# A change to a kernel

A Trainium2 kernel in raw Bass. Each change is traced through the code before it is run; then its result is given, and at the end why.

## The inputs

From the reference program:

~~~python
D_MODEL = 1024
BATCH = 1
SEQ = 2048
DEPTH = 1
HEAD_DIM = 64
ROPE_THETA = 10000.0
RMS_EPS = 1e-6
NEG_INF = -1e30
DIL_PAIRS = ((128, 1), (512, 4), (2048, 16))
DIL_HEADS = 4
DIL_TOTAL_HEADS = len(DIL_PAIRS) * DIL_HEADS
DIL_W = DIL_TOTAL_HEADS * HEAD_DIM
DIL_BLOCK = 64
SWA_Q_HEADS = 8
SWA_KV_HEADS = 2
SWA_WINDOW = 128
SWA_BLOCK = 128
SWA_QW = SWA_Q_HEADS * HEAD_DIM
SWA_KVW = SWA_KV_HEADS * HEAD_DIM
N_BRANCHES = 2
IN_SPLITS = tuple(int(v) for v in np.cumsum([DIL_W, DIL_W, DIL_W, SWA_QW, SWA_KVW, SWA_KVW, D_MODEL]))
IN_WIDTH = 3 * DIL_W + SWA_QW + 2 * SWA_KVW + N_BRANCHES * D_MODEL
MOE_GROUPS = 4
EXPERTS_PER_GROUP = 8
N_EXPERTS = MOE_GROUPS * EXPERTS_PER_GROUP
TOP_K = 2
D_EXPERT = 512
MOE_BLOCK = 128
N_MOD = 6
kernel_name = 'hybrid_dilated_swa_hmoe_adaln_encoder'
_drawn_inputs = setup_inputs
def setup_inputs(seed: int = 0) -> dict:
    key = jax.random.key(seed)
    ks = jax.random.split(key, 20)
    f32 = jnp.float32
    nrm = lambda k, shape, fan: jax.random.normal(k, shape, f32) * (fan ** -0.5)
    L, D = DEPTH, D_MODEL
    return {
        'x': jax.random.normal(ks[0], (BATCH, SEQ, D), f32),
        'c': jax.random.normal(ks[1], (BATCH, D), f32),
        'positions': jnp.broadcast_to(jnp.arange(SEQ, dtype=jnp.int32), (BATCH, SEQ)),
        'w_ada': nrm(ks[2], (L, D, N_MOD * D), D),
        'b_ada': 0.02 * jax.random.normal(ks[3], (L, N_MOD * D), f32),
        'g_mix': 1.0 + 0.05 * jax.random.normal(ks[4], (L, D), f32),
        'w_in': nrm(ks[5], (L, D, IN_WIDTH), D),
        'sink_logits': jax.random.normal(ks[6], (L, SWA_Q_HEADS), f32),
        'w_branch_a': nrm(ks[7], (L, DIL_HEADS * HEAD_DIM, D), DIL_HEADS * HEAD_DIM),
        'w_branch_b': nrm(ks[8], (L, SWA_QW, D), SWA_QW),
        'w_out': nrm(ks[9], (L, D, D), D),
        'g_ffn': 1.0 + 0.05 * jax.random.normal(ks[10], (L, D), f32),
        'w_group': nrm(ks[11], (L, D, MOE_GROUPS), D),
        'b_group': 0.01 * jax.random.normal(ks[12], (L, MOE_GROUPS), f32),
        'w_route': nrm(ks[13], (L, D, N_EXPERTS), D),
        'b_route': 0.01 * jax.random.normal(ks[14], (L, N_EXPERTS), f32),
        'w_expert_gate': nrm(ks[15], (L, N_EXPERTS, D, D_EXPERT), D),
        'w_expert_up': nrm(ks[16], (L, N_EXPERTS, D, D_EXPERT), D),
        'w_expert_down': nrm(ks[17], (L, N_EXPERTS, D_EXPERT, D), D_EXPERT),
        'g_final': 1.0 + 0.05 * jax.random.normal(ks[18], (D,), f32),
    }
def setup_inputs(seed=0):
    import zlib
    import numpy as np
    out = dict(_drawn_inputs(seed))
    spreads = {}
    factors = {'sink_logits': 8.0, 'b_group': 3.189, 'b_route': 3.824}
    for name, (base, spread) in spreads.items():
        noise = np.random.default_rng([zlib.crc32(name.encode()), seed]).standard_normal(out[name].shape)
        drawn = base * np.exp(spread * noise) if base else spread * noise
        out[name] = __import__('jax').numpy.asarray(drawn.astype(out[name].dtype))
    for name, factor in factors.items():
        out[name] = (out[name] * factor).astype(out[name].dtype)
    return out
~~~

## The kernel

This version passes the check below. Parts that the changes do not touch are left out, as marked.

~~~python
import numpy as np
import concourse.bass as bass
from concourse import mybir
from contextlib import ExitStack
F32 = mybir.dt.float32
F32R = mybir.dt.float32r
BF16 = mybir.dt.bfloat16
F16 = mybir.dt.float16
I32 = mybir.dt.int32
ALU = mybir.AluOpType
ACT = mybir.ActivationFunctionType
AX = mybir.AxisListType
ds = bass.ds
P = 128
SEQ = 2048
D = 1024
KD = D // P
TT = SEQ // P
HD = 64
HALF = HD // 2
DILATIONS = (1, 4, 16)
DIL_HEADS = 4
SWA_HEADS = 8
# ... lines 24 to 28 left out
E = 32
GROUPS = 4
PER_GROUP = E // GROUPS
DE = 512
KE = DE // P
BLK = 128
MAX_BLOCKS = SEQ * 2 // BLK + E
CHUNK = 512
PAD_ROWS = P
ROUND = 4
# ... lines 39 to 52 left out
PIECE = PASS_COLS // 2
SWA_T0 = 3 * TILES_PER_GROUP
STEPS = 4 * TILES_PER_GROUP
STAT = HD + 2
OUT_K = 6
GATE_COLS = KD * 2 * P + OUT_K * P
CHUNKS = SEQ // CHUNK
# ... lines 60 to 62 left out
class Chain:
    def __init__(self, eng, sem):
        self.eng, self.sem, self.n = eng, sem, 0
    def __call__(self, ins):
        ins.then_inc(self.sem, 1)
# ... lines 68 to 82 left out
def body(nc, A, out, ctx, debug):
# ... lines 84 to 87 left out
    o_swa = dram("o_swa", [SEQ, SWA_HEADS * HD])
    rows_d = dram("mod_rows", [N_MOD, D])
    oT_d = dram("oT_d", [P, OUT_K, SEQ])
# ... lines 91 to 94 left out
    class Plan:
        def __init__(self, at):
            self.at = at
        def __call__(self, name, shape, dt=F32):
            size = int(np.prod(shape[1:])) * {F32: 4, F32R: 4, I32: 4, BF16: 2, F16: 2}[dt]
            t = nc.alloc_sbuf_tensor_at("sb_" + name, shape, dt, offset=self.at)
            self.at += (size + 31) // 32 * 32
            return t
# ... lines 103 to 105 left out
    ident = keep("ident", [P, P])
# ... lines 107 to 161 left out
    assert m0.at <= top_start, (m0.at, top_start)
    m4 = Plan(after_hT)
    hT_lo = Plan(after_hT - KD * SEQ * 4)("hT_lo", [P, KD, SEQ], F32R)
# ... lines 165 to 170 left out
    after_weights = m4.at
    o_hi = [m4(f"o_hi{c}", [P, OUT_K, CHUNK], F32R) for c in range(2)]
    same_place = Plan(m4.at)
    o_in = [same_place(f"o_in{c}", [P, OUT_K, CHUNK]) for c in range(2)]
# ... lines 175 to 189 stand in the diff
    scatter_idx = tables("scatter_idx", [P, MAX_BLOCKS + 1], I32)
    gather_idx = tables("gather_idx", [P, MAX_BLOCKS + 1], I32)
    expert_of = tables("expert_of", [1, MAX_BLOCKS + 1], I32)
    ends = tables("ends", [1, E], I32)
    m5 = Plan(tables.at)
    logits = m5("logits", [P, TT, GROUPS + E])
    wo_raw = [m5(f"wo_raw{c}", [P, D]) for c in range(4)]
    wo_hi = m5("wo_hi", [P, KD, D], F32R)
    wo_lo = m5("wo_lo", [P, KD, D], F32R)
    gt1b = m5("gt1b", [P, D])
    A2b = m5("A2b", [P, D])
    B2b = m5("B2b", [P, D])
# ... lines 202 to 204 left out
    x_in = [m5(f"x_in{c}", [P, D]) for c in range(2)]
    x1 = [m5(f"x1{c}", [P, D]) for c in range(2)]
# ... lines 207 to 209 left out
    zero_rows = m5("zero_rows", [PAD_ROWS // 2, D])
# ... lines 211 to 256 left out
    m8 = Plan(tables.at)
    xg = m8("xg", [P, D])
    x_hiT = m8("x_hiT", [P, KD, P], F32R)
    x_loT = m8("x_loT", [P, KD, P], F32R)
    hg = m8("hg", [P, DE])
    h_hiT = m8("h_hiT", [P, KE, P], F32R)
    h_loT = m8("h_loT", [P, KE, P], F32R)
    y_sb = m8("y_sb", [P, D])
    gi = m8("gi", [P, 1], I32)
    si = m8("si", [P, 1], I32)
    dn_hi = m8("dn_hi", [P, KE, D], F32R)
# ... lines 268 to 286 stand in the diff
    O_ps = ctx.enter_context(nc.psum_tensor("O_ps", [P, 512], F32))
    PS = [bank[0], bank[1], bank[2], S_ps[:, 0, :], S_ps[:, 1, :], E_ps[:, 0, :], E_ps[:, 1, :], O_ps]
    sems = {}
    def sem(name):
        if name not in sems:
            sems[name] = ctx.enter_context(nc.semaphore(name))
        return sems[name]
# ... lines 294 to 357 left out
    def _(sp):
# ... lines 359 to 361 left out
        def ada_half(n):
            j, h = n // 2, n % 2
            wait(sp, sem("mod_mm"), n - 3)
            sp.dma_start(wada[n % 4][:], wv[:, h * (KD // 2):(h + 1) * (KD // 2), j * CHUNK:(j + 1) * CHUNK]).then_inc(sem(f"slot_in{n % 4}"), 16)
# ... lines 366 to 376 left out
        for j in range(MOD_CHUNKS):
            for h in range(2):
                ada_half(2 * j + h)
            if j == 0:
# ... lines 381 to 387 left out
                sp.dma_start(sink_bc[:], A["sink_logits"][0:1, :].broadcast_to([P, SWA_HEADS])).then_inc(sem("pos_in"), 16)
# ... lines 389 to 402 left out
        def step(T, c, gs, loads):
            g = gs[4]
            if g is not None:
# ... lines 406 to 408 left out
                for u in units(g):
# ... lines 410 to 415 left out
                    else:
                        dst = o_swa[ds(tok, P), ds(s * 256 + u * 128, 128)].rearrange("p (h m) -> p h m", h=2)
# ... lines 418 to 426 left out
        def gate_piece(tile, j, last_use):
            wait(sp, sem("g_lo_ready"), last_use)
            cols = slice(j * (GATE_COLS // 2), (j + 1) * (GATE_COLS // 2))
            sp.dma_start(g_raw[j][:], gv[ds(tile, 1), :, cols].rearrange("a p m -> (a p) m")).then_inc(sem(f"g_in{j}"), 16)
# ... lines 431 to 454 stand in the diff
            with sp.Fori(0, KD // 2) as i:
                for c in range(2):
# ... lines 457 to 461 left out
        branch_inputs(0, 0)
        chunk_loops(sp, chunk)
# ... lines 464 to 479 stand in the diff
                sp.wait_ge(sem("zero_rows"), 1)
                sp.dma_start(h2_d[SEQ:SEQ + PAD_ROWS // 2, :], zero_rows[:]).then_inc(sem("pads_out"), 16)
        def tile_out(t, c):
            sp.wait_ge(sem("h2_ready"), t + 1)
            sp.dma_start(x1_d[ds(t * P, P), :], x1[c][:]).then_inc(sem(f"x1_out{c}"), 16)
            sp.dma_start(h2_d[ds(t * P, P), :], h2[c][:]).then_inc(sem(f"x1_out{c}"), 16)
# ... lines 486 to 493 stand in the diff
            sp.wait_ge(sem(f"x1_out{c}"), 32 * (TT // 2))
        sp.wait_ge(sem("pads_out"), 16)
        sp.sem_inc(sem("h2_stored"), 1)
        sp.wait_ge(sem("logits_ready"), TT)
        sp.dma_start(r_bias[:], A["b_rt"][0:1, :].broadcast_to([P, GROUPS + E])).then_inc(sem("rows_in"), 16)
# ... lines 499 to 509 left out
        def expert_in(e):
            for j in range(PIECES):
# ... lines 512 to 515 left out
                elif j < RING - KE:
                    sp.wait_ge(sem("gu_lo_ready"), KD * e + RING + j + 1)
                else:
                    sp.wait_ge(sem("dn_lo_ready"), KE * e - RING + j + 1)
# ... lines 520 to 523 left out
        expert_in(0)
        with sp.Fori(1, E - 1) as e:
            expert_in(e)
# ... lines 527 to 553 stand in the diff
        last_round(1, True)
        with sp.Fori(2, TT // ROUND - 1) as q:
            last_round(q, True)
# ... lines 557 to 562 left out
    def _(pool):
        ch = Chain(pool, sem("pool_chain"))
        ch(nc.gpsimd.memset(ident[:], 0.0))
        ch(nc.gpsimd.memset(ones_row[:], 1.0))
        ch.join()
        nc.gpsimd.affine_select(out=ident[:], in_=ident[:], compare_op=ALU.not_equal, fill=1.0, base=0,
# ... lines 569 to 592 left out
        def lower_piece(n, c):
            pool.wait_ge(sem("w_hi_ready"), n + 1)
            k = weight_row(n)
            cols = slice(c * PIECE, (c + 1) * PIECE)
            raw = w_raw[c][:].rearrange("p (a m) -> p a m", a=1)
            nc.gpsimd.tensor_tensor(w_lo[:, ds(k, 1), cols], raw, w_hi[:, ds(k, 1), cols].bitcast(F32), ALU.subtract).then_inc(sem("w_lo_ready"), 1)
# ... lines 599 to 619 left out
        def lower_gate(n, c):
                for j in range(2):
                    pool.wait_ge(sem("g_hi_ready"), 2 * n + j + 1)
                    cols = slice(j * (GATE_COLS // 2), (j + 1) * (GATE_COLS // 2))
                    nc.gpsimd.tensor_tensor(g_lo[c][:, cols], g_raw[j][:], g_hi[c][:, cols].bitcast(F32), ALU.subtract).then_inc(sem("g_lo_ready"), 1)
        lower_gate(0, 0)
# ... lines 626 to 632 stand in the diff
                pool.wait_ge(sem("m_hi_ready"), 2 * i + c + 1)
                nc.gpsimd.tensor_tensor(m_lo[c][:], m_in[c][:], m_hi[c][:].bitcast(F32), ALU.subtract).then_inc(sem("m_lo_ready"), 1)
        pool.wait_ge(sem("logits_ready"), TT)
# ... lines 636 to 650 left out
        def gather_block(g):
            nc.gpsimd.tensor_copy(gi[:], gather_idx[:, ds(g, 1)]).then_inc(sem("gi_ready"), 1)
            pool.wait_ge(sem("gi_ready"), g + 1)
            pool.sem_inc(sem("row_dmas"), 1)
            nc.gpsimd.indirect_dma_start(xg[:], None, h2_d, bass.IndirectOffsetOnAxis(ap=gi[:, 0:1], axis=0)).then_inc(sem("xg_in"), 16)
        def scatter_block(g):
# ... lines 657 to 659 left out
            pool.sem_inc(sem("row_dmas"), 1)
            nc.gpsimd.indirect_dma_start(y_d, bass.IndirectOffsetOnAxis(ap=si[:, 0:1], axis=0), y_sb[:], None).then_inc(sem("y_out"), 16)
        pool.sem_inc(sem("y_free"), 1)
# ... lines 663 to 665 left out
        with pool.Fori(1, total) as g:
# ... lines 667 to 670 left out
            pool.sem_inc(sem("y_free"), 1)
        scatter_block(total - 1)
        pool.wait_ge(sem("y_out"), 16 * total)
        pool.sem_inc(sem("experts_done"), 1)
    @block.scalar
    def _(act):
        act.wait_ge(sem("c_in"), 16)
        nc.scalar.activation(c_sil[:], c_col[:], ACT.Silu).then_inc(sem("c_silu"), 1)
        def raise_tile(T, c, g):
            tok = first_token(g, tile_of(T))
            nc.scalar.activation(h_hi[c][:], hT[:, :, ds(tok, P, step=dilation(g))], ACT.Copy).then_inc(sem("h_hi_ready"), 1)
        def raise_piece(n, c):
# ... lines 683 to 685 left out
            nc.scalar.activation(w_hi[:, ds(k, 1), c * PIECE:(c + 1) * PIECE], raw, ACT.Copy).then_inc(sem("w_hi_ready"), 1)
# ... lines 687 to 694 left out
        def scale_row(t):
            act.wait_ge(sem("rstd"), t // ROUND + 1)
            wait(act, sem("xT_done"), t - 1)
            nc.scalar.activation(xn[t % 2][:], x_round[t // ROUND % 2][:, t % ROUND, :], ACT.Copy, scale=rstd1[:, t % ROUND:t % ROUND + 1]).then_inc(sem("xn_ready"), 1)
# ... lines 699 to 726 left out
        def step(T, c, gs, loads):
# ... lines 728 to 732 left out
            def probs_T(u):
# ... lines 734 to 739 left out
                nc.scalar.activation(eT[:, :, 0:w], src, ACT.Copy).then_inc(sem("eT_ready"), 1)
# ... lines 741 to 761 left out
        def raise_gate(n, c):
            act.wait_ge(sem("gates_done"), n + 1)
            for j in range(2):
                act.wait_ge(sem(f"g_in{j}"), 16 * (n + 1))
                cols = slice(j * (GATE_COLS // 2), (j + 1) * (GATE_COLS // 2))
                nc.scalar.activation(g_hi[c][:, cols], g_raw[j][:], ACT.Copy).then_inc(sem("g_hi_ready"), 1)
        def raise_chunk(q, k, cc):
# ... lines 769 to 786 stand in the diff
            with act.Fori(0, KD // 2) as i:
                for c in range(2):
                    n = KD * q + 2 * i + c
                    raise_gate(n + 1, 1 - c)
                    act.wait_ge(sem("gates_done"), n + 3)
                    for j in range(2):
                        last = nc.scalar.activation(sig[:, j, :], PS[4 * c + j][:], ACT.Sigmoid)
                    last.then_inc(sem("sig_ready"), 1)
                    if more:
                        raise_chunk(q + 1, 2 * i + c, 1 - cc)
                    act.wait_ge(sem("merged"), n + 1)
                    act.dma_start(mT_d[:, ds(2 * i + c, 1), ds(q * CHUNK, CHUNK)], mg[c][:].rearrange("p (a s) -> p a s", a=1)).then_inc(sem(f"mT_out{c}"), 16)
        for c in range(2):
            act.sem_inc(sem(f"mT_out{c}"), 16)
        chunk_loops(act, gate_chunk)
# ... lines 802 to 809 stand in the diff
            nc.scalar.activation(m_hi[c][:], m_in[c][:], ACT.Copy).then_inc(sem("m_hi_ready"), 1)
        def norm_tile(t, c):
            act.wait_ge(sem("x1_ready"), t + 1)
# ... lines 813 to 815 left out
        def evict_tile(t):
            act.wait_ge(sem("h2T_done"), t + 1)
            for j in range(2):
# ... lines 819 to 825 stand in the diff
        high_tile(2, 0, 1)
        evict_tile(0)
        norm_tile(1, 1)
# ... lines 829 to 835 left out
        with act.Fori(1, TT // 2 - 1) as i:
# ... lines 837 to 842 left out
        def gate_up_high(e, k, slot, count):
            act.wait_ge(sem(f"ring_in{slot}"), count)
            nc.scalar.activation(gu[:, ds(gu_row(e, 0, k), 1), :], w_in[slot][:].rearrange("p (a n) -> p a n", a=1), ACT.Copy).then_inc(sem("gu_hi_ready"), 1)
# ... lines 846 to 849 left out
        def down_high(g, e, extra=0):
            wait(act, sem("down_done"), g)
            for k in range(KE):
                slot = (KD + k) % RING
                act.wait_ge(sem(f"ring_in{slot}"), ring_count(e, KD + k) - extra)
                nc.scalar.activation(dn_hi[:, k, :], w_in[slot][:], ACT.Copy).then_inc(sem("dn_hi_ready"), 1)
# ... lines 856 to 868 left out
        def block(g):
            act.wait_ge(sem("gu_done"), g + 1)
            wait(act, sem("hT_done"), g)
            nc.scalar.activation(hg[:], PS[0][:], ACT.Silu).then_inc(sem("silu_done"), 1)
# ... lines 873 to 876 left out
            nc.scalar.activation(h_hiT[:], PS[6][:].rearrange("p (k s) -> p k s", k=KE), ACT.Copy).then_inc(sem("hT_high"), 1)
# ... lines 878 to 880 left out
        act.sem_inc(sem("y_ready"), 1)
# ... lines 882 to 900 left out
        def weigh(q, r):
            t = ROUND * q + r
            act.wait_ge(sem(f"slot_in{r}"), 16 * (MOD_LOADS + OUT_LOADS) + 32 * (q + 1))
            wait(act, sem(f"out_stored{r}"), 16 * q)
            act.sem_inc(sem("last_waits"), 1)
            w0 = pair_w[:, ds(t, 1), 0:1].rearrange("p a b -> p (a b)")
            nc.scalar.activation(acc_row(t), yp[r][:, 0, :], ACT.Copy, scale=w0).then_inc(sem("first_weighed"), 1)
# ... lines 908 to 910 left out
        def last_round(q, more):
            for r in range(ROUND):
# ... lines 913 to 921 left out
                act.sem_inc(sem("last_waits"), 1)
# ... lines 923 to 930 left out
    def _(dve):
        ch = Chain(dve, sem("dve_chain"))
        link = lambda ins: (ch(ins), ch.join())
        def take_row(j):
# ... lines 935 to 942 left out
            if n in (1, 4):
                dve.wait_ge(sem("g_in"), 32 if n == 1 else 48)
                half = gain[:, (j % 2) * CHUNK:(j % 2 + 1) * CHUNK]
                nc.vector.scalar_tensor_tensor(mod_row[j % 4][:], src, 1.0, half, ALU.add, ALU.mult).then_inc(sem("mod_row"), 1)
            else:
                nc.vector.tensor_copy(mod_row[j % 4][:], src).then_inc(sem("mod_row"), 1)
        def row_stats(q):
            dve.wait_ge(sem("sumsq"), ROUND * (q + 1))
            nc.vector.tensor_scalar(ms1[:], ssq1[:], 1.0 / D, EPS, ALU.mult, ALU.add).then_inc(sem("meansq"), 1)
# ... lines 952 to 978 left out
        nc.vector.tensor_scalar(turn[:], turn[:], -1.0, float(np.pi / 2), ALU.mult, ALU.add).then_inc(sem("reduced"), 1)
# ... lines 980 to 991 left out
        def rotary(S, g):
# ... lines 993 to 1003 left out
            nc.vector.tensor_tensor(tmp4[:, :, HALF:HD], r4[:, :, 0:HALF], sin_b, ALU.mult).then_inc(sem("rot_parts"), 1)
            dve.wait_ge(sem("rot_parts"), S + 1)
            nc.vector.tensor_tensor(qk_rot[:, 0:nh * HD], qk_rot[:, 0:nh * HD], qk_tmp[:, 0:nh * HD], ALU.add).then_inc(sem("rot_done"), 1)
        def step(T, c, gs, loads):
# ... lines 1008 to 1025 left out
            for u in (0, 1):
                if g2 is not None and u in units(g2):
# ... lines 1028 to 1038 left out
                    nc.vector.tensor_tensor(e, src, m, ALU.add).then_inc(sem("masked"), 1)
# ... lines 1040 to 1043 left out
                    nc.vector.tensor_reduce(mx[:], e, AX.X, ALU.max).then_inc(sem("maxed"), 1)
                    dve.wait_ge(sem("maxed"), n + 1)
                    wait(dve, sem(f"o_out{c}{u}"), 8 * (S - c) if u == 0 else 8 * (S - c) - 8 * SWA_T0)
                    negm = o_row[c][u][:, :, HD:HD + 1].rearrange("p h a -> p (h a)")
                    if g2 < 3:
                        nc.vector.tensor_scalar(negm, mx[:], -SCALE, None, ALU.mult).then_inc(sem("max_ready"), 1)
                    else:
                        head = ((S // TT) % 2) * 4 + 2 * u
                        nc.vector.scalar_tensor_tensor(negm, mx[:], -SCALE, nsink[:, ds(head, 2)], ALU.mult, ALU.min).then_inc(sem("nm_step"), 1)
                        dve.wait_ge(sem("nm_step"), n - SWA_T0 + 1)
                        nc.vector.tensor_tensor(snk[c][u][:], negm, sink_bc[:, ds(head, 2)], ALU.add).then_inc(sem("max_ready"), 1)
                if g3 is not None and u in units(g3):
# ... lines 1056 to 1062 left out
                    else:
                        den = row[:, :, HD + 1:HD + 2].rearrange("p h a -> p (h a)")
                        nc.vector.tensor_tensor(rden[:], den, esk[1 - c][u][:], ALU.add).then_inc(sem("den_step"), 1)
# ... lines 1066 to 1068 left out
                        rb = rden[:].rearrange("p (h a) -> p h a", a=1).broadcast_to([P, 2, HD])
                        nc.vector.tensor_tensor(row[:, :, 0:HD], src, rb, ALU.mult).then_inc(sem("o_done"), 1)
            if gs[1] == 3 and g2 != 3:
                rotary(T, 3)
        schedule(dve, step)
        def lower_chunk(q, k, cc):
# ... lines 1075 to 1108 stand in the diff
            nc.vector.tensor_tensor(o_lo[cc][:], o_in[cc][:], o_hi[cc][:].bitcast(F32), ALU.subtract).then_inc(sem("o_lo_ready"), 1)
            with dve.Fori(0, KD // 2) as i:
                for c in range(2):
                    n = KD * q + 2 * i + c
                    dve.wait_ge(sem("sig_ready"), n + 1)
                    dve.wait_ge(sem(f"mT_out{c}"), 16 * ((KD // 2) * q + i + 1))
                    nc.vector.tensor_tensor(sig[:, 0, :], sig[:, 0, :], PS[4 * c + 2][:], ALU.mult)
                    nc.vector.tensor_tensor(sig[:, 1, :], sig[:, 1, :], PS[4 * c + 3][:], ALU.mult).then_inc(sem("gated"), 1)
                    dve.wait_ge(sem("gated"), n + 3)
                    nc.vector.tensor_tensor(mg[c][:], sig[:, 0, :], sig[:, 1, :], ALU.add).then_inc(sem("merged"), 1)
                    if more:
                        lower_chunk(q + 1, 2 * i + c, 1 - cc)
        chunk_loops(dve, gate_chunk)
        for k in range(KD):
            dve.wait_ge(sem("wo_hi_ready"), k + 1)
            nc.vector.tensor_tensor(wo_lo[:, k, :], wo_raw[k % 4][:], wo_hi[:, k, :].bitcast(F32), ALU.subtract).then_inc(sem("wo_lo_ready"), 1)
        dve.wait_ge(sem("rows_in"), 64)
        def residual(t, c, i):
            dve.wait_ge(sem("y_done"), t + 1)
            wait(dve, sem(f"x1_out{c}"), 32 * i)
            for j in range(2):
                last = nc.vector.tensor_tensor(x1[c][:, j * 512:(j + 1) * 512], PS[2 * c + j][:], gt1b[:, j * 512:(j + 1) * 512], ALU.mult)
# ... lines 1131 to 1133 left out
            nc.vector.tensor_tensor(x1[c][:], x1[c][:], x_in[c][:], ALU.add).then_inc(sem("x1_ready"), 1)
            dve.wait_ge(sem("sumsq"), 1 * TT + t + 1)
            nc.vector.tensor_scalar(st2[:, 1:2], st2[:, 0:1], 1.0 / D, EPS, ALU.mult, ALU.add).then_inc(sem("meansq"), 1)
# ... lines 1137 to 1139 left out
            nc.vector.scalar_tensor_tensor(h2[c][:], x1[c][:], st2[:, 3:4], A2b[:], ALU.mult, ALU.mult).then_inc(sem("h2_scaled"), 1)
            dve.wait_ge(sem("h2_scaled"), t + 1)
            nc.vector.tensor_tensor(h2[c][:], h2[c][:], B2b[:], ALU.add).then_inc(sem("h2_ready"), 1)
        def take_logits(t):
            dve.wait_ge(sem("logits_done"), t + 1)
# ... lines 1145 to 1155 stand in the diff
        dve.wait_ge(sem("dve_chain"), ch.n)
        rb = r_bias[:].rearrange("p (a n) -> p a n", a=1).broadcast_to([P, TT, GROUPS + E])
        link(nc.vector.tensor_tensor(logits[:], logits[:], rb, ALU.add))
        gl = logits[:, :, 0:GROUPS]
        def wide(ap, n):
            return ap[:].broadcast_to([P, TT, n])
        def first_best(vals, n, best, eq, idx, oh_out):
            link(nc.vector.tensor_reduce(best[:].rearrange("p t a -> p (t a)"), vals, AX.X, ALU.max))
            link(nc.vector.tensor_tensor(eq[:], vals, wide(best, n), ALU.is_equal))
            link(nc.vector.scalar_tensor_tensor(eq[:], eq[:], -float(n), iota_e[:, :, 0:n], ALU.mult, ALU.add))
            link(nc.vector.tensor_reduce(idx[:].rearrange("p t a -> p (t a)"), eq[:], AX.X, ALU.min))
# ... lines 1167 to 1169 left out
        link(nc.vector.tensor_scalar(gsel[:], gsel[:], -NEG, NEG, ALU.mult, ALU.add))
        pen = gsel[:].rearrange("p t (g a) -> p (t g) a", a=1).broadcast_to([P, TT * GROUPS, PER_GROUP])
# ... lines 1172 to 1178 left out
        nc.vector.tensor_tensor(both[:], oh[0][:], oh[1][:], ALU.add).then_inc(sem("both_ready"), 1)
# ... lines 1180 to 1229 left out
        dve.sem_inc(sem("tables_ready"), 1)
# ... lines 1231 to 1237 left out
        def down_low(e):
            for k in range(KE):
                dve.wait_ge(sem("dn_hi_ready"), KE * e + k + 1)
                nc.vector.tensor_tensor(dn_lo[:, k, :], w_in[(KD + k) % RING][:], dn_hi[:, k, :].bitcast(F32), ALU.subtract).then_inc(sem("dn_lo_ready"), 1)
# ... lines 1242 to 1246 left out
        def block(g):
            dve.wait_ge(sem("silu_done"), g + 1)
            nc.vector.tensor_tensor(hg[:], hg[:], PS[1][:], ALU.mult).then_inc(sem("h_ready"), 1)
            rows_low(g + 1)
            dve.wait_ge(sem("hT_high"), g + 1)
            nc.vector.tensor_tensor(h_loT[:], PS[6][:].rearrange("p (k s) -> p k s", k=KE), h_hiT[:].bitcast(F32), ALU.subtract).then_inc(sem("hT_ready"), 1)
# ... lines 1253 to 1270 left out
        def total_row(q, r):
            t = ROUND * q + r
            steps_done = [0]
            def link3(ins):
                steps_done[0] += 1
                ins.then_inc(sem("last_step"), 1)
# ... lines 1277 to 1282 left out
            nc.vector.tensor_tensor(row, row, xl[r][:], ALU.add).then_inc(sem("acc_ready"), 1)
        def means(q):
            dve.wait_ge(sem("sumsq"), 2 * TT + ROUND * (q + 1))
            nc.vector.tensor_scalar(ms3[:], ssq3[:], 1.0 / D, EPS, ALU.mult, ALU.add).then_inc(sem("meansq"), 1)
# ... lines 1287 to 1290 left out
        def finish(t, r):
            nc.vector.scalar_tensor_tensor(acc_row(t), acc_row(t), rstd3[:, r:r + 1], gfb[:], ALU.mult, ALU.mult).then_inc(sem("out_ready"), 1)
# ... lines 1293 to 1315 left out
    def _(pe):
        pe.wait_ge(sem("ident_ready"), 1)
        pe.wait_ge(sem("c_silu"), 1)
        def mod_chunk(j):
            wait(pe, sem("mod_row"), j - 1)
            out_row = bank[j % 2][0:1, :]
            for k in range(KD):
                n = 2 * j + k // (KD // 2)
                if k % (KD // 2) == 0:
                    pe.wait_ge(sem(f"slot_in{n % 4}"), 16 * (n // 4 + 1))
# ... lines 1326 to 1330 left out
            nc.tensor.matmul(out_row, ident[0:MOD_CHUNKS, j:j + 1], bias_rows[:], start=False, stop=True).then_inc(sem("mod_mm"), 1)
# ... lines 1332 to 1416 left out
                            last = nc.tensor.matmul(O_ps[:, h * HD:(h + 1) * HD].rearrange("p (a m) -> p a m", a=1), eT[:, h, j * P:(j + 1) * P], v,
                                                    start=(j == 0), stop=(j == nj - 1))
                    last.then_inc(sem("pv_done"), 1)
# ... lines 1420 to 1437 stand in the diff
                    n = KD * q + 2 * i + c
                    pe.wait_ge(sem("x_lo_ready"), KD * (q + 1))
# ... lines 1440 to 1448 left out
                    jobs += [(3, k, off + k * P, k == 2, k == OUT_K - 1, o_k) for k in range(2, OUT_K)]
                    for dst, k, col, first, last_k, xs in jobs:
                        if dst == 2 and k == 0:
                            pe.wait_ge(sem("o_lo_ready"), q + 1)
                        for a, (w, x) in enumerate(parts(gw, xs(k))):
                            last = nc.tensor.matmul(PS[4 * c + dst][:].rearrange("p (a n) -> p a n", a=1), w[:, col:col + P], x,
# ... lines 1455 to 1457 left out
        def out_tile(t, c, halves):
            for j in halves:
                for k in range(KD):
                    if isinstance(t, int) and t == 0 and j == 0:
                        pe.wait_ge(sem("wo_lo_ready"), k + 1)
                    for a, (x, w) in enumerate(((m_hi, wo_hi), (m_hi, wo_lo), (m_lo, wo_hi))):
                        last = nc.tensor.matmul(PS[2 * c + j][:], x[c][:, k, :], w[:, k, j * 512:(j + 1) * 512],
                                                start=(k == 0 and a == 0), stop=(k == KD - 1 and a == 2))
            if halves[-1] == 1:
                last.then_inc(sem("y_done"), 1)
        def turn_tile(t, c):
            pe.wait_ge(sem("h2_ready"), t + 1)
            wait(pe, sem("h2T_ready"), t)
            for k in range(KD):
                last = nc.tensor.transpose(PS[4 + k // 4][:, (k % 4) * P:(k % 4 + 1) * P], h2[c][:, k * P:(k + 1) * P], ident[:])
            last.then_inc(sem("h2T_done"), 1)
        def route_tile(t):
            pe.wait_ge(sem("h2T_ready"), t + 1)
            wait(pe, sem("logits_ready"), t)
            for k in range(KD):
                last = nc.tensor.matmul(PS[6][:, 0:GROUPS + E], h2T[:, k, :], w_rt[:, k, :], start=(k == 0), stop=(k == KD - 1))
            last.then_inc(sem("logits_done"), 1)
        pe.wait_ge(sem("rows_in"), 64)
# ... lines 1481 to 1499 stand in the diff
        M = both[:].rearrange("p t e -> p (t e)")
        nc.tensor.matmul(PS[0][:, 0:TT * E], tri[:], M, start=True, stop=False)
        for back in range(1, TT):
            nc.tensor.matmul(PS[0][:, back * E:TT * E], all_ones[:], M[:, 0:(TT - back) * E], start=False, stop=(back == TT - 1))
        for t in range(TT):
            last = nc.tensor.matmul(PS[1][:, 0:E], all_ones[:], M[:, t * E:(t + 1) * E], start=(t == 0), stop=(t == TT - 1))
        last.then_inc(sem("ranks_done"), 1)
        pe.sem_inc(sem("oh_free"), 2)
        def place(t):
            for k in range(2):
                pe.wait_ge(sem("oh_ready"), 2 * t + k + 1)
                edge = isinstance(t, int)
                nc.tensor.matmul(PS[2][:, 0:2 * MAX_BLOCKS], lane_oh[k][:], blk_oh[k][:].rearrange("p a b -> p (a b)"),
                                 start=(edge and t == 0 and k == 0), stop=(edge and t == TT - 1 and k == 1)).then_inc(sem("oh_free"), 1)
        place(0)
        with pe.Fori(1, TT - 1) as t:
# ... lines 1516 to 1535 left out
        def down(g, e):
            pe.wait_ge(sem("hT_ready"), g + 1)
            pe.wait_ge(sem("dn_lo_ready"), KE * (e + 1))
# ... lines 1539 to 1595 left out
~~~

## The check

Each version is built for the chip and then run in the instruction-level simulator with its race detector on. The run must end, and the outputs must be finite and agree with the reference within bounds. A version can fail by a data race, a semaphore race, a deadlock, NaN or inf, wrong values, a read of memory that it has not written, or a refusal by the build. The simulator fills memory that was never written with NaN and refuses most reads of bytes that still belong to an earlier tile.

## Change 1, to the kernel above

~~~diff
--- before.py
+++ after.py
@@ -175,15 +175,15 @@
     o_lo = [m4(f"o_lo{c}", [P, OUT_K, CHUNK], F32R) for c in range(2)]
     assert m4.at <= nc.sbuf_usable_end, m4.at
     m3 = Plan(after_weights)
-    od = [m3(f"od{c}", [P, 3, DIL_HEADS * STAT]) for c in range(2)]
-    ob = [m3(f"ob{c}", [P, SWA_HEADS * HD]) for c in range(2)]
-    wsum = m3("wsum", [P, 3, DIL_HEADS * HD])
-    oa = m3("oa", [P, DIL_HEADS * HD])
-    oT = [m3(f"oT{c}", [P, OUT_K, P]) for c in range(2)]
-    nmin = m3("nmin", [P, DIL_HEADS])
-    wg = m3("wg", [P, 3, DIL_HEADS])
-    wden = m3("wden", [P, 3, DIL_HEADS])
-    dsum = m3("dsum", [P, DIL_HEADS])
+    od = [m3(f"od{c}", [P, 2, 3, DIL_HEADS * STAT]) for c in range(2)]
+    ob = [m3(f"ob{c}", [P, 2, SWA_HEADS * HD]) for c in range(2)]
+    wsum = m3("wsum", [P, 2, 3, DIL_HEADS * HD])
+    oa = m3("oa", [P, 2, DIL_HEADS * HD])
+    oT = [m3(f"oT{c}", [P, OUT_K, 2 * P]) for c in range(2)]
+    nmin = m3("nmin", [P, 2, DIL_HEADS])
+    wg = m3("wg", [P, 2, 3, DIL_HEADS])
+    wden = m3("wden", [P, 2, 3, DIL_HEADS])
+    dsum = m3("dsum", [P, 2, DIL_HEADS])
     assert m3.at <= nc.sbuf_usable_end, m3.at
     tables = Plan(after_hT - KD * SEQ * 4)
     pair_w = tables("pair_w", [P, TT, 2])
@@ -268,19 +268,22 @@
     dn_lo = m8("dn_lo", [P, KE, D], F32R)
     gu = m8("gu", [P, 4 * KD, 2 * DE], F32R)
     assert m8.at - 2 * KD * 2 * DE * 4 >= m6.at
+    ring_at = m8.at
     w_in = [m8(f"w_in{s}", [P, 2 * DE]) for s in range(RING)]
     assert m8.at <= nc.sbuf_usable_end, (m8.at, nc.sbuf_usable_end)
     m9 = Plan(tables.at)
     yp = [m9(f"yp{r}", [P, 2, D]) for r in range(ROUND)]
-    xl = [m9(f"xl{r}", [P, D]) for r in range(ROUND)]
     acc = m9("acc", [P, 2 * ROUND, D])
     sq3 = m9("sq3", [P, D])
-    gt2b = m9("gt2b", [P, D])
-    gfb = m9("gfb", [P, D])
     ssq3 = m9("ssq3", [P, ROUND])
     ms3 = m9("ms3", [P, ROUND])
     rms3 = m9("rms3", [P, ROUND])
     rstd3 = m9("rstd3", [P, ROUND])
+    assert m9.at <= ring_at
+    early = Plan(ring_at)
+    gt2b = early("gt2b", [P, D])
+    gfb = early("gfb", [P, D])
+    xl = [early(f"xl{r}", [P, D]) for r in range(ROUND)]
     bank = [ctx.enter_context(nc.psum_tensor(f"bank{i}", [P, 512], F32)) for i in range(3)]
     S_ps = ctx.enter_context(nc.psum_tensor("S_ps", [P, 2, 512], F32))
     E_ps = ctx.enter_context(nc.psum_tensor("E_ps", [P, 2, 512], F32))
@@ -431,24 +434,31 @@
         for j in range(2):
             gate_piece(0, j, 0)
         odv = o_dil.rearrange("g (t p) m -> p t g m", p=P)
-        obv = o_swa.rearrange("(t p) m -> p t m", p=P)
-        def merge_in(t, c):
-            sp.dma_start(od[c][:], odv[:, ds(t, 1)].rearrange("p a g m -> p (a g) m")).then_inc(sem(f"od_in{c}"), 16)
-            sp.dma_start(ob[c][:], obv[:, ds(t, 1)].rearrange("p a m -> p (a m)")).then_inc(sem(f"od_in{c}"), 16)
-        def merge_out(t, c):
-            sp.wait_ge(sem("oT_ready"), t + 2)
-            sp.dma_start(oT_d[:, :, ds(t * P, P)], oT[c][:]).then_inc(sem(f"oT_out{c}"), 16)
+        obv = o_swa.rearrange("(i u p) m -> p i u m", p=P, u=2)
+        def dilated_in(i, c):
+            for u in range(2):
+                sp.dma_start(od[c][:, u], odv[:, ds(2 * i + u, 1)].rearrange("p a g m -> p (a g) m")).then_inc(sem(f"od_in{c}"), 16)
+        def windowed_in(i, c):
+            sp.dma_start(ob[c][:], obv[:, ds(i, 1)].rearrange("p a u m -> p (a u) m")).then_inc(sem(f"od_in{c}"), 16)
+        def merge_out(i, c):
+            sp.wait_ge(sem("oT_ready"), 2 * i + 4)
+            sp.dma_start(oT_d[:, :, ds(i * 2 * P, 2 * P)], oT[c][:]).then_inc(sem(f"oT_out{c}"), 16)
         for c in range(2):
             sp.sem_inc(sem(f"oT_out{c}"), 16)
-            merge_in(c, c)
-        with sp.Fori(0, TT // 2 - 1) as i:
+            dilated_in(c, c)
+            windowed_in(c, c)
+        with sp.Fori(0, TT // 4 - 1) as i:
             for c in range(2):
-                merge_out(2 * i + c, c)
-                merge_in(2 * i + c + 2, c)
+                pair = 2 * i + c
+                sp.wait_ge(sem("oa_ready"), pair + 1)
+                dilated_in(pair + 2, c)
+                sp.wait_ge(sem("oT_done"), 2 * pair + 3)
+                windowed_in(pair + 2, c)
+                merge_out(pair, c)
         for c in range(2):
-            merge_out(TT - 2 + c, c)
+            merge_out(TT // 2 - 2 + c, c)
         for c in range(2):
-            sp.wait_ge(sem(f"oT_out{c}"), 16 * (TT // 2 + 1))
+            sp.wait_ge(sem(f"oT_out{c}"), 16 * (TT // 4 + 1))
         def branch_inputs(q, cc):
             sp.dma_start(o_in[cc][:], oT_d[:, :, ds(q * CHUNK, CHUNK)]).then_inc(sem("o_in"), 16)
         def chunk(q, cc, more):
@@ -464,16 +474,17 @@
         wov = A["w_out"].rearrange("a (k p) n -> p (a k) n", p=P)
         sp.wait_ge(sem("merged"), CHUNKS * KD)
         sp.wait_ge(sem("g_lo_ready"), 2 * CHUNKS * KD + 2)
-        for c in range(2):
-            sp.wait_ge(sem(f"mT_out{c}"), 16 * (CHUNKS * KD // 2 + 1))
         def tile_in(t, c):
             sp.dma_start(m_in[c][:], mT_d[:, :, ds(t * P, P)]).then_inc(sem(f"m_in{c}"), 16)
             sp.dma_start(x_in[c][:], xv[:, ds(t, 1), :].rearrange("p a n -> p (a n)")).then_inc(sem(f"x_in{c}"), 16)
         for k in range(KD):
             wait(sp, sem("wo_lo_ready"), k - 3)
             sp.dma_start(wo_raw[k % 4][:], wov[:, k, :]).then_inc(sem(f"slot_in{k % 4}"), 16)
+            if k == 0:
+                for c in range(2):
+                    sp.wait_ge(sem(f"mT_out{c}"), 16 * (CHUNKS * KD // 2 + 1))
+                tile_in(0, 0)
             if k == 3:
-                tile_in(0, 0)
                 for n, (t, row) in enumerate(((gt1b, 2), (A2b, 4), (B2b, 3))):
                     sp.dma_start(t[:], rows_d[row:row + 1, :].broadcast_to([P, D])).then_inc(sem("rows_in"), 16)
                 sp.dma_start(w_rt[:], A["w_rt"].rearrange("(k p) n -> p k n", p=P)).then_inc(sem("rows_in"), 16)
@@ -486,8 +497,11 @@
         tile_in(1, 1)
         with sp.Fori(0, TT // 2 - 1) as i:
             for c in range(2):
-                tile_out(2 * i + c, c)
-                tile_in(2 * i + c + 2, c)
+                t = 2 * i + c
+                sp.wait_ge(sem("m_lo_ready"), t + 1)
+                sp.wait_ge(sem("x1_ready"), t + 1)
+                tile_in(t + 2, c)
+                tile_out(t, c)
         for c in range(2):
             tile_out(TT - 2 + c, c)
         for c in range(2):
@@ -527,27 +541,32 @@
         for k in range(KE):
             sp.wait_ge(sem("dn_lo_ready"), KE * (E - 2) + k + 1)
             dn_piece(E - 1, k, (KD + k) % RING)
-        sp.wait_ge(sem("experts_done"), 1)
+        sp.wait_ge(sem("dn_lo_ready"), KE * E)
         for t, row in ((gt2b, rows_d[5:6, :]), (gfb, A["g_final"].rearrange("(a n) -> a n", a=1))):
             sp.dma_start(t[:], row.broadcast_to([P, D])).then_inc(sem("rows_in"), 16)
         yv = y_d[0:2 * SEQ, :].rearrange("(t p two) n -> p t two n", p=P, two=2)
         x1v = x1_d.rearrange("(t p) n -> p t n", p=P)
         ov = out.rearrange("a (t p) n -> p (a t) n", p=P)
-        def last_in(t, r):
+        def x1_in(t, r):
+            sp.dma_start(xl[r][:], x1v[:, ds(t, 1)].rearrange("p a n -> p (a n)")).then_inc(sem(f"slot_in{r}"), 16)
+        def outputs_in(t, r):
             sp.dma_start(yp[r][:], yv[:, ds(t, 1)].rearrange("p a two n -> p (a two) n")).then_inc(sem(f"slot_in{r}"), 16)
-            sp.dma_start(xl[r][:], x1v[:, ds(t, 1)].rearrange("p a n -> p (a n)")).then_inc(sem(f"slot_in{r}"), 16)
         def last_out(t, r):
             sp.wait_ge(sem("out_ready"), t + 1)
             sp.dma_start(ov[:, ds(t, 1), :].rearrange("p a n -> p (a n)"), acc_row(t)).then_inc(sem(f"out_stored{r}"), 16)
         for r in range(ROUND):
             sp.sem_inc(sem(f"out_stored{r}"), 16)
-            last_in(r, r)
+            x1_in(r, r)
+        sp.wait_ge(sem("experts_done"), 1)
+        for r in range(ROUND):
+            outputs_in(r, r)
         def last_round(q, more):
             for r in range(ROUND):
                 t = ROUND * q + r
                 if more:
                     sp.wait_ge(sem("acc_ready"), t + 1)
-                    last_in(t + ROUND, r)
+                    outputs_in(t + ROUND, r)
+                    x1_in(t + ROUND, r)
                 if not isinstance(t, int) or t >= LAG:
                     last_out(t - LAG, (r - LAG) % ROUND)
         last_round(0, True)
@@ -626,7 +645,7 @@
         with pool.Fori(0, CHUNKS * KD // 2) as i:
             for c in range(2):
                 lower_gate(2 * i + c + 1, 1 - c)
-        pool.wait_ge(sem("wo_hi_ready"), 1)
+        pool.wait_ge(sem("wo_hi_ready"), 2)
         nc.gpsimd.memset(zero_rows[:], 0.0).then_inc(sem("zero_rows"), 1)
         with pool.Fori(0, TT // 2) as i:
             for c in range(2):
@@ -769,18 +788,19 @@
             nc.scalar.activation(x_hi[cc][:, ds(k, 1), :], hT[:, ds(k, 1), ds(q * CHUNK, CHUNK)], ACT.Copy).then_inc(sem("x_hi_ready"), 1)
         act.wait_ge(sem("o_done"), SWA_T0 + 2 * TILES_PER_GROUP)
         raise_gate(0, 0)
-        act.sem_inc(sem("oT_ready"), 1)
-        with act.Fori(0, TT // 2) as i:
+        act.sem_inc(sem("oT_ready"), 2)
+        with act.Fori(0, TT // 4) as i:
             for c in range(2):
-                t = 2 * i + c
-                act.wait_ge(sem("wg_in"), t + 1)
+                pair = 2 * i + c
+                act.wait_ge(sem("wg_in"), pair + 1)
                 nc.scalar.activation(wg[:], wg[:], ACT.Exp).then_inc(sem("wg_exp"), 1)
-                if c == 0:
-                    raise_chunk(0, i, 0)
-                act.wait_ge(sem("oT_done"), t + 2)
+                raise_chunk(0, pair, 0)
                 act.wait_ge(sem(f"oT_out{c}"), 16 * (i + 1))
-                nc.scalar.activation(oT[c][:, 0:2, :], PS[0][:, 0:2 * P].rearrange("p (k s) -> p k s", k=2), ACT.Copy)
-                nc.scalar.activation(oT[c][:, 2:OUT_K, :], PS[1][:, 0:4 * P].rearrange("p (k s) -> p k s", k=4), ACT.Copy).then_inc(sem("oT_ready"), 1)
+                for u in range(2):
+                    act.wait_ge(sem("oT_done"), 2 * pair + u + 2)
+                    cols = slice(u * P, (u + 1) * P)
+                    nc.scalar.activation(oT[c][:, 0:2, cols], PS[2 * u][:, 0:2 * P].rearrange("p (k s) -> p k s", k=2), ACT.Copy)
+                    nc.scalar.activation(oT[c][:, 2:OUT_K, cols], PS[2 * u + 1][:, 0:4 * P].rearrange("p (k s) -> p k s", k=4), ACT.Copy).then_inc(sem("oT_ready"), 1)
         def gate_chunk(q, cc, more):
             act.wait_ge(sem("o_in"), 16 * (q + 1))
             nc.scalar.activation(o_hi[cc][:], o_in[cc][:], ACT.Copy).then_inc(sem("o_hi_ready"), 1)
@@ -802,8 +822,7 @@
         def high_out(k):
             act.wait_ge(sem(f"slot_in{k % 4}"), 16 * (MOD_LOADS + k // 4 + 1))
             nc.scalar.activation(wo_hi[:, k, :], wo_raw[k % 4][:], ACT.Copy).then_inc(sem("wo_hi_ready"), 1)
-        for k in range(4):
-            high_out(k)
+        high_out(0)
         def high_tile(t, c, i):
             act.wait_ge(sem(f"m_in{c}"), 16 * (i + 1))
             wait(act, sem("y_done"), t - 1)
@@ -819,7 +838,7 @@
                 last = nc.scalar.activation(h2T[:, 4 * j:4 * j + 4, :], PS[4 + j][:].rearrange("p (k s) -> p k s", k=4), ACT.Copy)
             last.then_inc(sem("h2T_ready"), 1)
         high_tile(0, 0, 0)
-        for k in range(4, KD):
+        for k in range(1, KD):
             high_out(k)
         high_tile(1, 1, 0)
         norm_tile(0, 0)
@@ -1075,34 +1094,33 @@
             dve.wait_ge(sem("x_hi_ready"), KD * q + k + 1)
             at = (slice(None), ds(k, 1), ds(q * CHUNK, CHUNK))
             nc.vector.tensor_tensor(hT_lo[at], hT[at], x_hi[cc][:, ds(k, 1), :].bitcast(F32), ALU.subtract).then_inc(sem("x_lo_ready"), 1)
-        with dve.Fori(0, TT // 2) as i:
+        with dve.Fori(0, TT // 4) as i:
             for c in range(2):
-                t = 2 * i + c
-                dve.wait_ge(sem(f"od_in{c}"), 32 * (i + 1))
-                rows = od[c][:].rearrange("p g (h m) -> p g h m", m=STAT)
-                negm = rows[:, :, :, HD:HD + 1].rearrange("p g h a -> p g (h a)")
-                den = rows[:, :, :, HD + 1:HD + 2].rearrange("p g h a -> p g (h a)")
-                flat = lambda t4: t4[:].rearrange("p g (h a) -> p (g h) a", a=1).broadcast_to([P, 3 * DIL_HEADS, HD])
-                per_h = lambda t2: t2[:].rearrange("p (a h) -> p a h", a=1).broadcast_to([P, 3, DIL_HEADS])
+                pair = 2 * i + c
+                dve.wait_ge(sem(f"od_in{c}"), 48 * (i + 1))
+                rows = od[c][:].rearrange("p u g (h m) -> p u g h m", m=STAT)
+                negm = rows[:, :, :, :, HD:HD + 1].rearrange("p u g h a -> p u g (h a)")
+                den = rows[:, :, :, :, HD + 1:HD + 2].rearrange("p u g h a -> p u g (h a)")
+                per_h = lambda t3: t3[:].rearrange("p u (a h) -> p u a h", a=1).broadcast_to([P, 2, 3, DIL_HEADS])
                 link_n = [0]
-                def link5(ins, last=6):
+                def link5(ins):
                     link_n[0] += 1
                     ins.then_inc(sem("merge_step"), 1)
-                    dve.wait_ge(sem("merge_step"), 8 * t + link_n[0])
-                link5(nc.vector.tensor_tensor(nmin[:], negm[:, 0, :], negm[:, 1, :], ALU.min))
-                link5(nc.vector.tensor_tensor(nmin[:], nmin[:], negm[:, 2, :], ALU.min))
+                    dve.wait_ge(sem("merge_step"), 8 * pair + link_n[0])
+                link5(nc.vector.tensor_tensor(nmin[:], negm[:, :, 0, :], negm[:, :, 1, :], ALU.min))
+                link5(nc.vector.tensor_tensor(nmin[:], nmin[:], negm[:, :, 2, :], ALU.min))
                 nc.vector.tensor_tensor(wg[:], per_h(nmin), negm, ALU.subtract).then_inc(sem("wg_in"), 1)
-                if c == 0:
-                    lower_chunk(0, i, 0)
-                dve.wait_ge(sem("wg_exp"), t + 1)
+                lower_chunk(0, pair, 0)
+                dve.wait_ge(sem("wg_exp"), pair + 1)
                 link5(nc.vector.tensor_tensor(wden[:], wg[:], den, ALU.mult))
-                link5(nc.vector.tensor_reduce(dsum[:], wden[:].rearrange("p g h -> p h g"), AX.X, ALU.add))
+                link5(nc.vector.tensor_reduce(dsum[:], wden[:].rearrange("p u g h -> p u h g"), AX.X, ALU.add))
                 link5(nc.vector.reciprocal(dsum[:], dsum[:]))
                 link5(nc.vector.tensor_tensor(wg[:], wg[:], per_h(dsum), ALU.mult))
-                link5(nc.vector.tensor_tensor(wsum[:].rearrange("p g (h m) -> p (g h) m", m=HD), rows.rearrange("p g h m -> p (g h) m")[:, :, 0:HD], flat(wg), ALU.mult))
-                link5(nc.vector.tensor_tensor(wsum[:, 0, :], wsum[:, 0, :], wsum[:, 1, :], ALU.add))
-                dve.wait_ge(sem("oT_done"), t + 1)
-                nc.vector.tensor_tensor(oa[:], wsum[:, 0, :], wsum[:, 2, :], ALU.add).then_inc(sem("oa_ready"), 1)
+                flat_wg = wg[:].rearrange("p u g (h a) -> p (u g h) a", a=1).broadcast_to([P, 2 * 3 * DIL_HEADS, HD])
+                link5(nc.vector.tensor_tensor(wsum[:].rearrange("p u g (h m) -> p (u g h) m", m=HD), rows.rearrange("p u g h m -> p (u g h) m")[:, :, 0:HD], flat_wg, ALU.mult))
+                link5(nc.vector.tensor_tensor(wsum[:, :, 0, :], wsum[:, :, 0, :], wsum[:, :, 1, :], ALU.add))
+                dve.wait_ge(sem("oT_done"), 2 * pair + 1)
+                nc.vector.tensor_tensor(oa[:], wsum[:, :, 0, :], wsum[:, :, 2, :], ALU.add).then_inc(sem("oa_ready"), 1)
         dve.sem_inc(sem("gated"), 2)
         def gate_chunk(q, cc, more):
             dve.wait_ge(sem("o_hi_ready"), q + 1)
@@ -1145,11 +1163,11 @@
             nc.vector.tensor_copy(logits[:, ds(t, 1), :], PS[6][:, 0:GROUPS + E].rearrange("p (a n) -> p a n", a=1)).then_inc(sem("logits_ready"), 1)
         residual(0, 0, 0)
         residual(1, 1, 0)
-        take_logits(0)
         with dve.Fori(1, TT // 2) as i:
             for c in range(2):
+                take_logits(2 * i + c - 2)
                 residual(2 * i + c, c, i)
-                take_logits(2 * i + c - 1)
+        take_logits(TT - 2)
         take_logits(TT - 1)
         dve.wait_ge(sem("rows_in"), 80)
         dve.wait_ge(sem("route_consts"), 1)
@@ -1420,18 +1438,19 @@
         schedule(pe, step)
         pe.sem_inc(sem("oT_done"), 1)
         pe.sem_inc(sem("gates_done"), 2)
-        with pe.Fori(0, TT // 2) as i:
+        with pe.Fori(0, TT // 4) as i:
             for c in range(2):
-                t = 2 * i + c
-                pe.wait_ge(sem("oa_ready"), t + 1)
-                pe.wait_ge(sem("oT_ready"), t + 1)
-                for k in range(2):
-                    nc.tensor.transpose(PS[0][:, k * P:(k + 1) * P], oa[:, k * P:(k + 1) * P], ident[:])
-                for k in range(4):
-                    last = nc.tensor.transpose(PS[1][:, k * P:(k + 1) * P], ob[c][:, k * P:(k + 1) * P], ident[:])
-                last.then_inc(sem("oT_done"), 1)
+                for u in range(2):
+                    pair = 2 * i + c
+                    pe.wait_ge(sem("oa_ready"), pair + 1)
+                    pe.wait_ge(sem("oT_ready"), 2 * pair + u + 1)
+                    for k in range(2):
+                        nc.tensor.transpose(PS[2 * u][:, k * P:(k + 1) * P], oa[:, u, k * P:(k + 1) * P], ident[:])
+                    for k in range(4):
+                        last = nc.tensor.transpose(PS[2 * u + 1][:, k * P:(k + 1) * P], ob[c][:, u, k * P:(k + 1) * P], ident[:])
+                    last.then_inc(sem("oT_done"), 1)
         parts = lambda w, x: ((w[0], x[0]), (w[0], x[1]), (w[1], x[0]))
-        pe.wait_ge(sem("oT_ready"), TT + 1)
+        pe.wait_ge(sem("oT_ready"), TT + 2)
         def gate_chunk(q, cc, more):
             with pe.Fori(0, KD // 2) as i:
                 for c in range(2):
@@ -1481,19 +1500,18 @@
         pe.wait_ge(sem("m_lo_ready"), 1)
         out_tile(0, 0, (0, 1))
         pe.wait_ge(sem("m_lo_ready"), 2)
-        out_tile(1, 1, (0,))
+        out_tile(1, 1, (0, 1))
         turn_tile(0, 0)
-        out_tile(1, 1, (1,))
-        route_tile(0)
         with pe.Fori(1, TT // 2) as i:
             for c in range(2):
                 t = 2 * i + c
                 pe.wait_ge(sem("m_lo_ready"), t + 1)
                 pe.wait_ge(sem("y_evicted"), t - 1)
                 out_tile(t, c, (0,))
+                route_tile(t - 2)
+                out_tile(t, c, (1,))
                 turn_tile(t - 1, 1 - c)
-                out_tile(t, c, (1,))
-                route_tile(t - 1)
+        route_tile(TT - 2)
         turn_tile(TT - 1, 1)
         route_tile(TT - 1)
         pe.wait_ge(sem("both_ready"), 1)
~~~

### Trace

1. The hunks in order.
 - m3: `od`, `ob`, `wsum`, `oa`, `oT`, `nmin`, `wg`, `wden`, `dsum` hold two token tiles each.
 - m9: `gt2b`, `gfb`, `xl` move to `early`, based at the `w_in` ring.
 - sp merge: pair loads into `od`/`ob` (`od_in`, now 48 per pair); stores of 256 columns to `oT_d`.
 - sp output phase: `tile_in(0, 0)` and the `mT_out` waits move to k == 0.
 - sp tile loop: `tile_in` goes before `tile_out`, with waits on `m_lo_ready` and `x1_ready`.
 - sp last phase: `gt2b`, `gfb`, `xl` load after `dn_lo_ready`; `yp` loads after `experts_done`.
 - pool: `zero_rows` waits for `wo_hi_ready` 2.
 - act: pair merge with banks PS[0..3]; `high_out(0)`, tile 0, then the rest.
 - dve: pair merge; `take_logits` goes before `residual`.
 - pe: pair transposes into PS[0..3]; `route_tile` is delayed by one tile.

2. Space in m3. `od` takes 2·6336 B, `ob` 2·4096, `wsum` 6144, `oa` 2048, `oT` 2·6144: 41344 B, plus under 400 B of small tiles. `o_hi` and `o_lo` take 4·12288 = 49152 B from the same `after_weights` and fit under the same limit. The asserts hold.
 Does the larger m3 collide with `o_in`? `o_in[0]` spans 24576 to 36864, over `wsum`, `oa` and part of `oT[0]`. `branch_inputs(0, 0)` follows `sp.wait_ge(sem(f"oT_out{c}"), 16 * (TT // 4 + 1))` = 80, which is 16 + four stores. Those stores follow every transpose, so every `oa` and `wsum` read is over. The waits that end attention (lines 418 to 426) are left out. A merge load from `o_dil` is only meaningful after them, and dve starts at `od_in`.

3. Merge loads. Pairs 0 and 1 give each `od_in{c}` 3·16 = 48, and dve waits `48 * (i + 1)`. At pair 0 sp waits `oa_ready` 1 before reloading `od[0]`. The last reader of `od` is the `wsum` multiply, whose `link5` wait precedes the `oa` instruction. `ob[0]` reloads after `oT_done` 3: initial 1 plus both transposes of pair 0. Can the next load's increments satisfy the current `od_in` wait? They are issued only after `oa_ready`, hence after that wait. The loop runs i = 0..2 and loads pairs 2 to 7; stores 6 and 7 follow.

4. Transpose counts. `oT_ready` starts at 2. PE at pair 0 needs 1 and 2; at pair 1, u = 0 it needs 3, meaning banks 0 and 1 were evicted; at pair 7, u = 1 it needs 16. Act waits `oT_done` 2 and 3 for pair 0, 16 and 17 for pair 7; the total is 1 + 16 = 17. dve overwrites `oa` for pair 1 after `oT_done` 3. `merge_out(i)` needs 2i + 4: at pair 7 that is 18 = 2 + 16. PE's final wait TT + 2 = 18 agrees.
 Could PE and act meet in a bank? While act reads PS[0] and PS[1], PE may write PS[2] and PS[3]; these are `bank[2]` and `S_ps[:, 0, :]`, separate banks. `oT[c]` reuse needs `oT_out{c}` 16(i+1): 32 at i = 1, after the first store.

5. Merge arithmetic and shapes. `link5` runs 2 + 6 = 8 times a pair, matching `8 * pair`. `negm` is [P,2,3,4]; `per_h(nmin)` has steps 4, 0, 1, so three free dims, and the Trainium skill gives the tensor-tensor layout as three 3-D patterns beside the channel count. `dsum` gets [P,2,4] from [P,2,4,3]. The `wsum` product merges (u g h) with uniform step 66 in `rows`, 64 in `wsum`, 1 in `wg`, giving [P,24,64]. Tile u of pair i is token tile 2i + u in `odv` (`2 * i + u`), in `obv` (`(i u p)`) and in the store columns, so values line up.
 Same-engine read-after-write is covered: each link waits for its own semaphore, and `wg` waits through `wg_exp`. `raise_chunk(0, pair, 0)` and `lower_chunk` run for pair 0..7 = KD rows, `x_hi_ready` 1..8. Within a pair act waits only for `wg_in` before it raises, and dve increments `wg_in` ahead of `lower_chunk`, so no cycle arises between them.

6. Output-phase start. `wo_raw[0]` is now loaded before the `mT_out` wait. Could it, or what follows, overwrite `mg` while the store reads it? tables takes 128 + 3·288 + 128 = 1120 B and `logits` 2304, so `wo_raw[0]` begins 3424 B into the 65536-byte `hT_lo` region. `wo_hi[:, 0, :]` begins at 19808 and `wo_lo[:, 0, :]` at 52576, ending at 56672. All three stay in `hT_lo`, below `after_hT` where m4 begins. PE's reads of `hT_lo` ended before `merged` = 32, awaited before the load. Piece k = 1 and `tile_in(0, 0)` follow the `mT_out` waits.
 `zero_rows` lies higher; pool now waits `wo_hi_ready` 2, which needs `slot_in1`, issued after those waits. That closes it. Deadlock? Act: piece 0, tile 0 (loaded at k == 0), piece 1; sp at k == 3 waits `zero_rows`, which needs only piece 1.

7. Tile loop on sp. `tile_in(t + 2, c)` overwrites `m_in[c]` and `x_in[c]`. Pool's subtract reads `m_in` after `m_hi_ready`, so `m_lo_ready` t + 1 covers act and pool. The add `x1[c] + x_in[c]` increments `x1_ready`, which covers `x_in`. The h2 and x1 buffers remain guarded by `32 * i` on `x1_out`.

8. Delayed routing. PE order is out 0, out 1, turn 0; t = 2: half 0, route 0, half 1, turn 1; t = 3: route 1, turn 2; t = 15: route 13, turn 14; then route 14, turn 15, route 15.
 `evict_tile` has no wait on `logits_done`: can it overwrite `h2T` too early? It waits `h2T_done` t + 1, and turn t always follows route t - 1. The Trainium skill says matmuls start and complete in program order, so that count covers the route's reads. Can `residual(t)` overwrite `h2[c]` while turn t - 2 reads it? It waits `y_done` t + 1, and out t follows turn t - 2 on PE.
 dve order: residual 0, 1; then take 0, residual 2, up to take 13, residual 15, take 14, 15. Take 0 needs route 0, which needs `h2T_ready` 1 and out 2 half 0; that half needs `m_lo_ready` 3 and `y_evicted` 1. Tile 2's load needs only `x1_ready` 1. Act: high 2, evict 0, norm 1; evict 0 needs turn 0, already issued. Turn 1 needs `h2_ready` 2 from residual 1, which dve ran before take 0. No cycle in the printed part; act's lines 829 to 842 are left out. Route at t = 2 waits `logits_ready` for 0, true at once.

9. Early last-phase loads. `early` needs 6·4096 = 24576 B. RING's definition is left out. The waits `KD * e + RING + j + 1` for j < RING - KE fit RING = 6: slots 0 and 1 last hold gate/up pieces 6 and 7, slots 2 to 5 the down pieces. Then `early` exactly covers the ring. `dn_lo_ready` = KE·E means all four down pieces have been read by dve, and by act before it through `dn_hi_ready`.
 Have pieces 6 and 7 in slots 0 and 1 been read? Act reads them before the later down pieces; the low pass behind `gu_lo_ready` is left out, so its engine and its order before `down_low(E - 1)` cannot be confirmed. PE reads `gu` and `dn_*`, never the ring.
 `yp` and `acc` remain behind `experts_done`. Act waits `32 * (q + 1)` on `slot_in{r}`, so the early `xl` load alone cannot satisfy it. Later `xl` loads follow `acc_ready` t + 1, whose instruction reads `xl[r]`.

10. Weighing. No printed line gives a fault. The riskiest new access is the load of `gt2b` and `gfb` over ring slots 0 and 1, closed by `sp.wait_ge(sem("dn_lo_ready"), KE * E)` provided the left-out low pass precedes the down pass. Second is the `wo_raw[0]` load ahead of `mT_out`, closed by its address and by `wo_hi_ready` 2. The forecast is a pass.

Verdict before the run: it passes the check (chance of passing: 84 in 100).

### Result

The version passed the check.

## Why change 1 passed

A near version failed with a data race:

~~~text
RaceCondition: Single-core race (core 0)
WRITE(sb_zero_rows_176) without proper synchronization with prior op READ(sb_mg0_127) that updates mT_out0 to 272, but this WRITE only waited on mT_out0 >= 256. The prior op is SDMA packets on HWDGE queue of Activation (qActDynamicHW) engines 0,1,2,3,4,5,6,7,8,9,10,11,12,13,14,15 (#30 on engine 0).
[cut]
~~~

From that version to this one:

~~~diff
--- before.py
+++ after.py
@@ -485,4 +485,5 @@
                     sp.wait_ge(sem(f"mT_out{c}"), 16 * (CHUNKS * KD // 2 + 1))
                 tile_in(0, 0)
+            if k == 3:
                 for n, (t, row) in enumerate(((gt1b, 2), (A2b, 4), (B2b, 3))):
                     sp.dma_start(t[:], rows_d[row:row + 1, :].broadcast_to([P, D])).then_inc(sem("rows_in"), 16)
@@ -645,5 +646,5 @@
             for c in range(2):
                 lower_gate(2 * i + c + 1, 1 - c)
-        pool.wait_ge(sem("wo_hi_ready"), 1)
+        pool.wait_ge(sem("wo_hi_ready"), 2)
         nc.gpsimd.memset(zero_rows[:], 0.0).then_inc(sem("zero_rows"), 1)
         with pool.Fori(0, TT // 2) as i:
~~~

The easiest place to break is the early start of the output phase. `zero_rows` shares bytes with `mg0`, which Activation's DMA queue still reads while it stores the last tile merged in `mg0` to `mT_d`. `mT_out0` ends at 16 + 16·16 = 272. The vector engine's largest wait on it is 16·16 = 256, so knowing that every tile is merged leaves the last store open.

In this version piece 0 of `wo_raw` is loaded before the `mT_out` waits, so `wo_hi_ready` 1 proves nothing about that store. Piece 1 is issued after `sp.wait_ge(sem(f"mT_out{c}"), 16 * (CHUNKS * KD // 2 + 1))`, which is 272. Therefore `pool.wait_ge(sem("wo_hi_ready"), 2)` puts the memset behind it.

The near version waited only for 1, and its message names exactly this: a write of `sb_zero_rows` against a read of `sb_mg0` that had "only waited on mT_out0 >= 256".

The other line, `if k == 3:`, keeps the new count reachable. In the near version the wait on `zero_rows` stood in the k == 0 block, before piece 1 was issued. A Pool wait for 2 there would close a cycle (from the code, not run). The rule comes from the code and the message: a wait for less than a DMA's full completion count does not free its source.

On a chip. No chip run of this version is shown, and a pass in the simulator leaves that open.

The trace in hindsight. The forecast was right. Step 6 decided it: it placed piece 0 inside the old `hT_lo` and put `zero_rows` behind `slot_in1`, and it tested the cycle. Step 10 ranks that risk second.

Step 2 is false in "`oa` and part of `oT[0]`": `oT[0]` spans 29056 to 35200 and `oT[1]` starts at 35200, so `o_in[0]`, ending at 36864, covers all of `oT[0]` and 1664 B of `oT[1]`. The wait for 80 on both `oT_out` semaphores still protects them. Step 8 is false in "needs only `x1_ready` 1": tile 2's load also waits for `m_lo_ready` 1.

Step 9 inferred the ring size and left the low pass open. Step 8 left part of act's loop open. The pass settles both for the simulator.

To carry over. When a load is moved ahead of a wait on a DMA store, recheck every semaphore count that used to imply that store's completion for writes over the store's source. Then check that any raised count can be reached before the issuing queue blocks on its result.
